# Final combine and final RMS norm reworked to run per 512-column half, with a split sum of squares for the sample block

A Trainium2 kernel in raw Bass, reviewed for correctness before it was run.

## The reference

~~~python
import jax, jax.numpy as jnp
from jax import lax
import numpy as np
D_MODEL = 1024
BATCH = 1
SEQ = 256
DEPTH = 2
DEC_BATCH = 8
DEC_SEQ = 8
PAST_LEN = 2048
PAGE_SIZE = 128
MIX_WIDTH = D_MODEL
SGU_HEADS = 4
SGU_WIDTH = MIX_WIDTH // 2
SGU_HEAD_DIM = SGU_WIDTH // SGU_HEADS
CHUNK = 128
POOL_WINDOWS = (2, 4, 8, 16)
POOL_GROUPS = len(POOL_WINDOWS)
POOL_WIDTH = MIX_WIDTH - SGU_WIDTH
POOL_GROUP_DIM = POOL_WIDTH // POOL_GROUPS
POOL_BUF = max(POOL_WINDOWS) - 1
IN_WIDTH = 2 * SGU_WIDTH + POOL_WIDTH
D_FF = 7 * D_MODEL // 2
N_EXPERTS = 8
TOP_K = 2
N_DENSE = (DEPTH + 1) // 2
N_MOE = DEPTH // 2
EPS = 1e-6
kernel_name = 'hybrid_sgu_pool_adaln_decoder_step'
def rmsnorm(x, g):
    xf = x.astype(jnp.float32)
    xf = xf * lax.rsqrt(jnp.mean(xf * xf, axis=-1, keepdims=True) + EPS)
    return xf.astype(x.dtype) * g
def head_layernorm(v, g, b):
    B, L, _ = v.shape
    vf = v.astype(jnp.float32).reshape(B, L, SGU_HEADS, SGU_HEAD_DIM)
    mu = jnp.mean(vf, axis=-1, keepdims=True)
    var = jnp.mean(jnp.square(vf - mu), axis=-1, keepdims=True)
    vn = ((vf - mu) * lax.rsqrt(var + EPS)).reshape(B, L, SGU_WIDTH)
    return vn.astype(v.dtype) * g + b
def adaln_params(c, w, b):
    mod = jax.nn.silu(c) @ w + b
    return jnp.split(mod[:, None, :], 6, axis=-1)
def modulate(x, g, shift, scale):
    return rmsnorm(x, g) * (1 + scale) + shift
def chunk_sgu(u, v_raw, g, b, sgu_w, sgu_b, chunk):
    B, L, _ = v_raw.shape
    v = head_layernorm(v_raw, g, b)
    vc = v.reshape(B, L // chunk, chunk, SGU_HEADS, SGU_HEAD_DIM)
    mask = jnp.tril(jnp.ones((chunk, chunk), dtype=bool))
    w = jnp.where(mask[None], sgu_w[:, :chunk, :chunk], 0).astype(v.dtype)
    bias = sgu_b[:, :chunk].T[None, None, :, :, None]
    mixed = jnp.einsum('hts,bnshd->bnthd', w, vc) + bias
    y = u * mixed.reshape(B, L, SGU_WIDTH)
    return y, v
def pool_mix(buf, p, pos, pool_w, pool_scale):
    B, L, _ = p.shape
    xpad = jnp.concatenate([buf.astype(p.dtype), p], axis=1)
    cs = jnp.cumsum(xpad.astype(jnp.float32), axis=1)
    cs = jnp.concatenate([jnp.zeros((B, 1, POOL_WIDTH), jnp.float32), cs], axis=1)
    pf = p.astype(jnp.float32)
    outs = []
    for gi, win in enumerate(POOL_WINDOWS):
        lo, hi = gi * POOL_GROUP_DIM, (gi + 1) * POOL_GROUP_DIM
        wsum = cs[:, POOL_BUF + 1:, lo:hi] - cs[:, POOL_BUF + 1 - win:POOL_BUF + 1 - win + L, lo:hi]
        cnt = jnp.minimum(win, pos + 1).astype(jnp.float32)[None, :, None]
        outs.append(wsum / cnt - pf[:, :, lo:hi])
    d = jnp.concatenate(outs, axis=-1).astype(p.dtype).reshape(B, L, POOL_GROUPS, POOL_GROUP_DIM)
    y = jnp.einsum('blgc,gcd->blgd', d, pool_w).reshape(B, L, POOL_WIDTH) * pool_scale
    return y, xpad[:, -POOL_BUF:]
def swiglu(h, w1, w3, w2):
    return (jax.nn.silu(h @ w1) * (h @ w3)) @ w2
def moe_swiglu(h, router_w, w1, w3, w2):
    B, L, D = h.shape
    t = h.reshape(B * L, D)
    logits = (t @ router_w).astype(jnp.float32)
    top_v, top_i = lax.top_k(logits, TOP_K)
    gates = jax.nn.softmax(top_v, axis=-1)
    out = jnp.zeros((B * L, D), jnp.float32)
    for e in range(N_EXPERTS):
        w_e = jnp.sum(jnp.where(top_i == e, gates, 0.0), axis=-1)
        out = out + w_e[:, None] * swiglu(t, w1[e], w3[e], w2[e]).astype(jnp.float32)
    return out.astype(h.dtype).reshape(B, L, D)
def setup_inputs(seed: int = 0) -> dict:
    key = jax.random.key(seed)
    ks = jax.random.split(key, 32)
    f32 = jnp.float32
    nrm = lambda k, shape, s: jax.random.normal(k, shape, f32) * s
    gain = lambda k, shape: 1.0 + nrm(k, shape, 0.02)
    return {
        'x_prompt': nrm(ks[0], (BATCH, SEQ, D_MODEL), 1.0),
        'x_sample': nrm(ks[1], (DEC_BATCH, DEC_SEQ, D_MODEL), 1.0),
        'state_pool': nrm(ks[2], (DEPTH, DEC_BATCH, POOL_BUF, POOL_WIDTH), 1.0),
        'c_prompt': nrm(ks[3], (BATCH, D_MODEL), 1.0),
        'c_sample': nrm(ks[4], (DEC_BATCH, D_MODEL), 1.0),
        'norm1_g': gain(ks[5], (DEPTH, D_MODEL)),
        'norm2_g': gain(ks[6], (DEPTH, D_MODEL)),
        'ada_w': nrm(ks[7], (DEPTH, D_MODEL, 6 * D_MODEL), 0.5 * D_MODEL ** -0.5),
        'ada_b': nrm(ks[8], (DEPTH, 6 * D_MODEL), 0.02),
        'w_in': nrm(ks[9], (DEPTH, D_MODEL, IN_WIDTH), D_MODEL ** -0.5),
        'v_norm_g': gain(ks[10], (DEPTH, SGU_WIDTH)),
        'v_norm_b': nrm(ks[11], (DEPTH, SGU_WIDTH), 0.02),
        'sgu_w': nrm(ks[12], (DEPTH, SGU_HEADS, CHUNK, CHUNK), CHUNK ** -0.5),
        'sgu_b': 1.0 + nrm(ks[13], (DEPTH, SGU_HEADS, CHUNK), 0.1),
        'pool_w': nrm(ks[14], (DEPTH, POOL_GROUPS, POOL_GROUP_DIM, POOL_GROUP_DIM), POOL_GROUP_DIM ** -0.5),
        'pool_scale': 1.0 + nrm(ks[15], (DEPTH, POOL_WIDTH), 0.1),
        'branch_a_g': gain(ks[16], (DEPTH, SGU_WIDTH)),
        'branch_b_g': gain(ks[17], (DEPTH, POOL_WIDTH)),
        'w_out': nrm(ks[18], (DEPTH, MIX_WIDTH, D_MODEL), MIX_WIDTH ** -0.5),
        'ffn_w1': nrm(ks[19], (N_DENSE, D_MODEL, D_FF), D_MODEL ** -0.5),
        'ffn_w3': nrm(ks[20], (N_DENSE, D_MODEL, D_FF), D_MODEL ** -0.5),
        'ffn_w2': nrm(ks[21], (N_DENSE, D_FF, D_MODEL), D_FF ** -0.5),
        'router_w': nrm(ks[22], (N_MOE, D_MODEL, N_EXPERTS), D_MODEL ** -0.5),
        'moe_w1': nrm(ks[23], (N_MOE, N_EXPERTS, D_MODEL, D_FF), D_MODEL ** -0.5),
        'moe_w3': nrm(ks[24], (N_MOE, N_EXPERTS, D_MODEL, D_FF), D_MODEL ** -0.5),
        'moe_w2': nrm(ks[25], (N_MOE, N_EXPERTS, D_FF, D_MODEL), D_FF ** -0.5),
        'final_g': gain(ks[26], (D_MODEL,)),
    }
def reference(x_prompt, x_sample, state_pool, c_prompt, c_sample, norm1_g, norm2_g, ada_w, ada_b,
              w_in, v_norm_g, v_norm_b, sgu_w, sgu_b, pool_w, pool_scale, branch_a_g, branch_b_g,
              w_out, ffn_w1, ffn_w3, ffn_w2, router_w, moe_w1, moe_w3, moe_w2, final_g):
    pos_p = jnp.arange(x_prompt.shape[1], dtype=jnp.int32)
    pos_s = PAST_LEN + jnp.arange(x_sample.shape[1], dtype=jnp.int32)
    buf_p0 = jnp.zeros((x_prompt.shape[0], POOL_BUF, POOL_WIDTH), x_prompt.dtype)
    def run_layer(l, x, c, buf, pos, chunk):
        sh1, sc1, gt1, sh2, sc2, gt2 = adaln_params(c, ada_w[l], ada_b[l])
        h = modulate(x, norm1_g[l], sh1, sc1)
        z = h @ w_in[l]
        u = jax.nn.gelu(z[..., :SGU_WIDTH])
        v_raw = jax.nn.gelu(z[..., SGU_WIDTH:2 * SGU_WIDTH])
        p = z[..., 2 * SGU_WIDTH:]
        ya, v = chunk_sgu(u, v_raw, v_norm_g[l], v_norm_b[l], sgu_w[l], sgu_b[l], chunk)
        yb, new_buf = pool_mix(buf, p, pos, pool_w[l], pool_scale[l])
        mix = jnp.concatenate([rmsnorm(ya, branch_a_g[l]), rmsnorm(yb, branch_b_g[l])], axis=-1) @ w_out[l]
        x = x + gt1 * mix
        h = modulate(x, norm2_g[l], sh2, sc2)
        if l % 2 == 0:
            f = swiglu(h, ffn_w1[l // 2], ffn_w3[l // 2], ffn_w2[l // 2])
        else:
            f = moe_swiglu(h, router_w[l // 2], moe_w1[l // 2], moe_w3[l // 2], moe_w2[l // 2])
        x = x + gt2 * f
        return x, new_buf, v
    xp, xs = x_prompt, x_sample
    bufs_p, bufs_s, vs_p, vs_s = [], [], [], []
    for l in range(DEPTH):
        xp, bp, vp = run_layer(l, xp, c_prompt, buf_p0, pos_p, CHUNK)
        xs, bs, vsm = run_layer(l, xs, c_sample, state_pool[l], pos_s, x_sample.shape[1])
        bufs_p.append(bp)
        bufs_s.append(bs)
        vs_p.append(vp[:, -CHUNK:])
        vs_s.append(vsm)
    y_prompt = rmsnorm(xp, final_g)
    y_sample = rmsnorm(xs, final_g)
    pool_state_prompt = jnp.stack(bufs_p, axis=0)
    pool_state_sample = jnp.stack(bufs_s, axis=0)
    chunk_v_prompt = jnp.stack(vs_p, axis=0)
    chunk_v_sample = jnp.stack(vs_s, axis=0)
    return (y_prompt, y_sample, pool_state_prompt, pool_state_sample, chunk_v_prompt, chunk_v_sample)
_drawn_inputs = setup_inputs
def setup_inputs(seed=0):
    import zlib
    import numpy as np
    out = dict(_drawn_inputs(seed))
    spreads = {}
    factors = {'norm2_g': 3.449,
     'v_norm_g': 2.907,
     'v_norm_b': 2.82,
     'branch_a_g': 6.145,
     'branch_b_g': 6.316,
     'final_g': 2.777}
    for name, (base, spread) in spreads.items():
        noise = np.random.default_rng([zlib.crc32(name.encode()), seed]).standard_normal(out[name].shape)
        drawn = base * np.exp(spread * noise) if base else spread * noise
        out[name] = __import__('jax').numpy.asarray(drawn.astype(out[name].dtype))
    for name, factor in factors.items():
        out[name] = (out[name] * factor).astype(out[name].dtype)
    return out
~~~

## The kernel before

This version passed the check below.

Parts that the change does not touch are left out, as marked.

~~~python
from contextlib import ExitStack
import numpy as np
import concourse.bass as bass
import concourse.mybir as mybir
F32 = mybir.dt.float32
F32R = mybir.dt.float32r
I32 = mybir.dt.int32
U32 = mybir.dt.uint32
ALU = mybir.AluOpType
ACT = mybir.ActivationFunctionType
AX = mybir.AxisListType
P = 128
D = 1024
KD = D // P
DEPTH = 2
NP_TOK = 256
NSEQ = 8
TS = 8
NS_TOK = NSEQ * TS
T = NP_TOK + NS_TOK
VBLK = (0, P, T - P)
BLK = [P, P, NS_TOK]
NBLK = len(BLK)
ROWS = 1 + NSEQ
NMOD = 6 * KD
QROWS = 32
TQ = T // 4
NORM_BANK = 5
H = 4
HALF = 512
BUF = 15
WIN = (2, 4, 8, 16)
PADP = 16
DFF = 3584
B = 512
KB = B // P
NSTEP = DFF // B
E = 8
EPS = 1e-6
NV = 84
R_N1, R_N2, R_ADAB, R_PS, R_AG, R_BG, R_FG = 0, 8, 16, 64, 68, 72, 76
RAW = 6
SPL = 3
EXTRA_MAX = 4
NI = E + EXTRA_MAX
AHEAD = 2
PAD = 4
N_IN, N_OUT, N_FFN = 6, 4, 6 * NSTEP
GROUP_COLS = 4 * B
GROUPS = [(0, 0, 4), (0, 0, 4), (0, 1, 8), (0, 2, 4), (0, 2, 4), (1, 0, 8), (1, 1, 8), (1, 2, 8)]
GROUP_AT = [sum(n for _, _, n in GROUPS[:g]) for g in range(len(GROUPS) + 1)]
FIRST_A, FIRST_B = 0, 1
SELF_A, SELF_B = [2, 6], [3, 7]
GATE2, NEXT = 4, 5
CHUNK = {SELF_B[0]: 4, GATE2: 5}
IN_ORDER = [[(0, 0), (0, 1), (1, 0), (1, 1), (0, 2), (1, 2)], [(0, 0), (1, 0), (0, 1), (1, 1), (0, 2), (1, 2)]]
FIRST_MIXER = [("ada", 4), ("in", 0, 2), ("ada", 4), ("in", 0, 2), ("ada", 4), ("in", 0, 1), ("ada", 4), ("in", 0, 1),
               ("ada", 4), ("out", 0, N_OUT)]
NEXT_MIXER = [("in", 1, 1), ("ada", 6), ("in", 1, 1), ("ada", 2)] + [("in", 1, 1), ("ada", 2)] * 4 + [("out", 1, N_OUT)]
PARTS = FIRST_MIXER + [("ffn", 0, 2), ("ada", 10), ("ffn", 0, 1), ("ada", 2), ("ffn", 0, N_FFN - 3)] + NEXT_MIXER
OUT_ORDER = [(1, 1), (1, 0), (0, 0), (0, 1)]
POOL_BANK = [1, 2, 3, 2]
LAST_BANK = [(0, 1), (6, 7), (2, 5)]
XS_BANK, XS_BANK0, LOGIT_BANK, RANK_BANK, IDX_BANK = (6, 7), (3, 7), 3, 7, 5
ROW_BANK = [6, 7, 7, 7, 4, 7, 4, 7]
TURN_BANK = [5, 7, 5, 1, 4, 5, 5, 5]
KIND = []
START, START_S = {}, {}
# ... lines 69 to 80 left out
U_OF_PLAIN = [u for u, (plain, _) in enumerate(KIND) if plain]
U_OF_SPLIT = [u for u, (plain, _) in enumerate(KIND) if not plain]
U_MOE, S_MOE = len(KIND), n_split
S_IN = [START_S["in", l] for l in range(DEPTH)]
S_OUT = [START_S["out", l] for l in range(DEPTH)]
S_FFN = START_S["ffn", 0]
U_FFN = U_OF_SPLIT[S_FFN + 4] - 4
def build_program(nc):
# ... lines 89 to 100 left out
    d = {n: nc.dram_tensor(f"in_{n}", s, F32, kind="ExternalInput").ap() for n, s in shapes.items()}
    d['tok_rows'] = nc.dram_tensor("tok_rows", (T, D), F32, kind="Internal").ap()
    d['slot_rows'] = nc.dram_tensor("slot_rows", (P, NBLK), F32, kind="Internal").ap()
    d['mod_rows'] = nc.dram_tensor("mod_rows", (3, KD * ROWS, P), F32, kind="Internal").ap()
    d['item_rows'] = nc.dram_tensor("item_rows", (NI * P, D), F32, kind="Internal").ap()
    o = [nc.dram_tensor(f"out_{i}", s, F32, kind="ExternalOutput").ap() for i, s in enumerate(out_shapes)]
    with ExitStack() as ctx:
        write_program(nc, ctx, d, o)
def write_program(nc, ctx, d, o):
    def sb(name, shape, dt=F32):
        return ctx.enter_context(nc.sbuf_tensor(name, shape, dt))
    def sem(name):
        return ctx.enter_context(nc.semaphore(name))
# ... lines 114 to 235 left out
    xrow = x[:].rearrange("p a b -> p (a b)")
    y0 = [htok[:, b, :] for b in range(NBLK)]
    y1 = [hrow[:, 0:D], hrow[:, D:2 * D], xrow[:, 0:D]]
    diag = hrow[:, 2 * D:2 * D + NBLK * P].rearrange("p (b t) -> p b t", t=P)
    vrow = pst[0:NV, 0:DEPTH * P].rearrange("p (a b) -> p a b", b=P)
    NEWROWS = NS_TOK + BUF
    sps = hrow[:, 0:H * NEWROWS].rearrange("p (h t) -> p h t", t=NEWROWS)
    iota_i = rstd[:, 0:P].bitcast(I32)
    ps = ctx.enter_context(nc.psum_tensor("ps", [P, 8, 512], F32))
# ... lines 245 to 326 left out
    s_cp = sem("s_cp")
    counted = sem("counted")
    fg_in = sem("fg_in")
    slot_ready = sem("slot_ready")
    idx_mm = sem("idx_mm")
    idx_ready = sem("idx_ready")
    idx_cp = sem("idx_cp")
    idx_seen = sem("idx_seen")
    pos_int = sem("pos_int")
    top_done = sem("top_done")
    exp_done = sem("exp_done")
    chosen_r = sem("chosen_r")
    rank_mm = sem("rank_mm")
    routed = sem("routed")
    gath = sem("gath")
    xs_tr = sem("xs_tr")
    xlo = sem("xlo")
    xhi = sem("xhi")
    e_si = sem("e_si")
    e_mu = sem("e_mu")
    e_tr = sem("e_tr")
    e_hi = sem("e_hi")
    e_lo = sem("e_lo")
    zero_out = sem("zero_out")
    y_cp = sem("y_cp")
    y_out = sem("y_out")
    y_free = sem("y_free")
    weights_done = sem("weights_done")
    slot_last = sem("slot_last")
    slots_out = sem("slots_out")
    slots_in = sem("slots_in")
    sel_ready = sem("sel_ready")
    last_hi = sem("last_hi")
    last_lo = sem("last_lo")
    last_mm = sem("last_mm")
    y_early = [sem(f"y_early{b}") for b in range(NBLK)]
    y_in = [sem(f"y_in{b}") for b in range(NBLK)]
    steps_done = sem("steps_done")
    y_sum = sem("y_sum")
    y_std = sem("y_std")
    y_done = sem("y_done")
    half_out = sem("half_out")
    half_down = sem("half_down")
    mixed = sem("mixed")
    mixed_hi = sem("mixed_hi")
    layer_in = sem("layer_in")
    N_C, N_VEC, N_X = 2, 8, 3
    block = ctx.enter_context(nc.Block())
    def wblock(w, r, c):
        return w[r * B:(r + 1) * B, c * B:(c + 1) * B].rearrange("(k p) n -> p k n", p=P)
    def step_units(w1, w3, w2, s):
        up = [wblock(w1, 0, s), wblock(w1, 1, s), wblock(w3, 0, s), wblock(w3, 1, s)] if s < NSTEP else []
        return up + ([wblock(w2, s - 1, 0), wblock(w2, s - 1, 1)] if s else [])
    def dyn_units(w1, w3, w2, s):
        def blk(w, r):
            return w[r * B:(r + 1) * B, bass.ts(s, B)].rearrange("(k p) n -> p k n", p=P)
        down = w2[bass.ts(s - 1, B), :]
        return [blk(w1, 0), blk(w1, 1), blk(w3, 0), blk(w3, 1)] + [
            down[:, c * B:(c + 1) * B].rearrange("(k p) n -> p k n", p=P) for c in range(2)]
    @block.sync
    def _(sp):
        def load(u, src, dst=None):
            if u >= RAW:
                plain, n = KIND[u - RAW]
                sp.wait_ge(plain_used if plain else lo_ready, n + 1)
            sp.dma_start(raw[:, u % RAW] if dst is None else dst, src).then_inc(raw_in[u % RAW], 16)
        def load_ada(g, i0, i1):
            l, part, _ = GROUPS[g]
            for i in range(i0, i1):
                u = U_OF_PLAIN[GROUP_AT[g] + i]
                if g <= FIRST_B:
                    half = [d['ada_w'][l][P * k:P * (k + 1), 0:GROUP_COLS].rearrange("p (c h n) -> p c h n", c=2, h=2)[:, :, g, :]
                            for k in (2 * i, 2 * i + 1)]
                    load(u, half[0], raw[:, u % RAW, 0:2])
                    sp.dma_start(raw[:, u % RAW, 2:4], half[1]).then_inc(half_in[u % RAW], 16)
                elif g in CHUNK:
                    load(u, d['ada_w'][l][2 * P * i:2 * P * (i + 1), D * CHUNK[g]:D * (CHUNK[g] + 1)].rearrange(
                        "(q p) n -> p q n", p=P), raw[:, u % RAW].rearrange("p (q c) n -> p q (c n)", q=2))
                else:
# ... lines 406 to 500 left out
        for b in range(NBLK):
            n = BLK[b]
            sp.wait_ge(y_done, b + 1)
            dst = o[0][0, b * P:(b + 1) * P, :] if b < 2 else o[1].rearrange("b t d -> (b t) d")
            sp.dma_start(dst, y1[b][0:n]).then_inc(y_stored, 16)
        sp.wait_ge(y_stored, 16 * NBLK)
        sp.wait_ge(stored, 16 * DEPTH * 3)
# ... lines 508 to 665 left out
    def _(act):
# ... lines 667 to 695 left out
        def std(n, bank, width):
            act.wait_ge(ssum, n + 1)
            a.activation(stdt[:], ps[:, bank, 0:T], ACT.Sqrt, scale=1.0 / width, bias=eps[:]).then_inc(std_ready, 1)
        def first_std():
            act.wait_ge(x_in, 16 * N_X)
            for b in range(NBLK):
# ... lines 702 to 704 left out
                a.activation(x_sq[0:n, 0:D], xtok[0:n, b, :], ACT.Square,
                             accum_out=v_mv[0:n, b, 0:1]).then_inc(row_sq, 1)
            act.wait_ge(row_sq, NBLK)
            act.wait_ge(zeroed, 1)
            a.activation(v_std[:, 0:2], v_mv[:, 0:2, 0], ACT.Sqrt, scale=1.0 / D, bias=eps[:])
            a.activation(v_std[0:NS_TOK, 2:3], v_mv[0:NS_TOK, 2, 0:1], ACT.Sqrt, scale=1.0 / D,
                         bias=eps[0:NS_TOK]).then_inc(std_ready, 1)
        def norm_std(l, which):
            n = 2 * l + which
            for k in range(0, KD, 2):
# ... lines 715 to 719 left out
                act.wait_ge(x_new, 4 * (n - 1) + k // 2 + 1)
                a.activation(sq[:, k:k + 2, :], x[:, k:k + 2, :], ACT.Square).then_inc(sq_ready, 1)
            act.wait_ge(ssum, 4 * l + 3 * which + 1)
            a.activation(rstd_q, ps[:, NORM_BANK, 0:TQ], ACT.Sqrt, scale=1.0 / D, bias=eps[:]).then_inc(std_ready, 1)
        def norm_affine(l, which):
            n = 2 * l + which
            for b in range(KD // 2):
# ... lines 727 to 729 left out
                for k in (2 * b, 2 * b + 1):
                    a.activation(hf[:, k, 0:NP_TOK], hf[:, k, 0:NP_TOK], ACT.Identity,
                                 scale=gain[:, l, which, k, 0:1],
                                 bias=mod[:, l, 3 * KD * which + k, 0:1]).then_inc(affine, 1)
                act.wait_ge(sampled, 4 * (n - 1) + b + 1)
                act.wait_ge(affine, 8 * (n - 1) + 2 * b + 2)
# ... lines 736 to 744 left out
        def yb_copy(l, gi):
            act.wait_ge(pool_mm, H * l + gi + 1)
            a.activation(yb[:, gi, :], ps[:, POOL_BANK[gi], 0:T], ACT.Copy,
                         scale=vec[:, l, R_PS + gi:R_PS + gi + 1]).then_inc(yb_done, 1)
        def p_copies(l, used):
            act.wait_ge(split_used, used)
# ... lines 751 to 762 left out
        def pool_norm(l):
            act.wait_ge(yb_done, H * (l + 1))
            for k in range(0, H, 2):
                a.activation(uT[:, k:k + 2, :], yb[:, k:k + 2, :], ACT.Square).then_inc(sq_ready, 1)
            act.wait_ge(v_var, l + 1)
            a.activation(v_std[:], v_mv[:, :, 1], ACT.Sqrt, bias=eps[:]).then_inc(v_sd, 1)
            std(4 * l + 1, 4, HALF)
            a.activation(etop[:, 0:1], eps[:], ACT.Gelu_apprx_tanh)
# ... lines 771 to 802 left out
        def mixer(l):
# ... lines 804 to 818 left out
            for k in range(0, H, 2):
                a.activation(sq[:, k:k + 2, :], uT[:, k:k + 2, :], ACT.Square).then_inc(sq_ready, 1)
            std(4 * l + 2, 0, HALF)
            mix_hi(l, 0, 4 * l + 2)
# ... lines 823 to 877 left out
        def tok_square(b, half):
            n = BLK[b]
            act.wait_ge(xtok_tr, half * NBLK + b + 1)
            a.activation(x_tok[0:n, b, half * HALF:(half + 1) * HALF], ps[0:n, 4 * half + b, :], ACT.Square,
                         accum_out=tok_ss[0:n, half, b:b + 1]).then_inc(tok_sq, 1)
        for b in range(NBLK):
            tok_square(b, 0)
        act.wait_ge(tok_sq, NBLK)
        a.activation(tok_sb[:], tok_ss[:, 0, :], ACT.Identity, scale=1.0 / D, bias=eps[:]).then_inc(tok_sq, 1)
        for b in range(NBLK):
            tok_square(b, 1)
        for b in range(NBLK):
            n = BLK[b]
            act.wait_ge(tok_sq, NBLK + 2 + b)
            a.activation(tok_sd[0:n, b:b + 1], tok_ss[0:n, 1, b:b + 1], ACT.Sqrt, scale=1.0 / D,
                         bias=tok_sb[0:n, b:b + 1]).then_inc(tok_std, 1)
        act.wait_ge(s_mm, 1)
        a.activation(s_tok[:, 0, :], ps[:, 7, 0:E], ACT.Copy).then_inc(s_cp, 1)
        a.activation(s_tok[0:NS_TOK, 1, :], ps[0:NS_TOK, 7, E:2 * E], ACT.Copy).then_inc(s_cp, 1)
        act.wait_ge(tok_rec, 1)
        for half in range(2):
            cols = slice(half * HALF, (half + 1) * HALF)
            for b in range(NBLK):
                n = BLK[b]
                act.wait_ge(xg_done, half * NBLK + b + 1)
                a.activation(htok[0:n, b, cols], htok[0:n, b, cols], ACT.Copy,
                             scale=tok_rs[0:n, b:b + 1]).then_inc(xg_scaled, 1)
        for b in range(NBLK):
            n = BLK[b]
# ... lines 907 to 911 left out
        a.activation(etop[:], dtop[:], ACT.Exp).then_inc(exp_done, 1)
        a.activation(v_std[:, 0:1], eps[:], ACT.Silu).then_inc(y_cp, 1)
        def xs_split_hi(n, banks=XS_BANK):
            for half in range(2):
# ... lines 916 to 932 left out
            e_up(3)
            e_silu_step(None)
            e_up(4)
            with act.Fori(1, NSTEP) as s:
                for j in range(1, 4):
                    e_up(j - 2, s)
                gt_split(i * NSTEP + s, gt_hi)
                for j in range(4, 6):
                    e_up(j - 2, s)
                e_silu_step(s)
                e_up(4, s)
            act.wait_ge(split_used, i * N_FFN + (S_MOE + N_FFN - 4))
            if last:
                gt_split(i * NSTEP + NSTEP, gt2_hi)
                e_up(N_FFN - 1)
                for c in range(2):
                    act.wait_ge(split_used, i * N_FFN + (S_MOE + N_FFN - 1 + c))
                    a.activation(ey_hi[:, c * B:(c + 1) * B], ps[:, 3 + c, :], ACT.Copy).then_inc(last_hi, 1)
                return
            xs_split_hi(i * 2 + 3)
            gt_split(i * NSTEP + NSTEP, gt2_hi)
            e_up(N_FFN - 1)
            e_up(N_FFN)
            e_up(N_FFN + 1)
            act.wait_ge(split_used, i * N_FFN + (S_MOE + N_FFN - 1))
            act.wait_ge(y_free, i + 1)
            a.activation(e_y[:, 0:B], ps[:, 3, :], ACT.Copy)
            act.wait_ge(split_used, i * N_FFN + (S_MOE + N_FFN))
            a.activation(e_y[:, B:D], ps[:, 4, :], ACT.Copy).then_inc(y_cp, 1)
        e_item(0, False)
        act.wait_ge(counted, 1)
        n_items = act.value_load(table[0:1, EXTRA_MAX:EXTRA_MAX + 1], min_val=E, max_val=NI)
        with act.Fori(1, n_items - 1) as item:
            e_item(item, False)
        act.wait_ge(routed, 1)
        e_item(act.value_load(table[0:1, EXTRA_MAX + 1:], min_val=E - 1, max_val=NI - 1), True)
        a.activation(v_std[:, 0:1], eps[:], ACT.Sqrt)
        def y_norm(b):
            n = BLK[b]
            act.wait_ge(y_sum, b + 1)
            a.activation(y0[b][0:n], y1[b][0:n], ACT.Square, accum_out=y_ss[0:n, b:b + 1]).then_inc(y_std, 1)
            act.wait_ge(y_std, 2 * b + 1)
            a.activation(y_sd[0:n, b:b + 1], y_ss[0:n, b:b + 1], ACT.Sqrt, scale=1.0 / D,
                         bias=eps[0:n]).then_inc(y_std, 1)
        for b in range(NBLK):
            y_norm(b)
    @block.vector
    def _(ve):
        v = nc.vector
        steps = [0]
        cur = [0]
        def step(ins):
            steps[0] += 1
            ins.then_inc(dve, 1)
            ve.wait_ge(dve, steps[0])
        def lo(s):
            u = U_OF_SPLIT[s]
            ve.wait_ge(hi_ready, s + 1)
            v.tensor_tensor(w_lo[:, s % SPL], raw[:, u % RAW], w_hi[:, s % SPL].bitcast(F32),
                            ALU.subtract).then_inc(lo_ready, 1)
        def lo_loop(u0, s0, j, per):
            ve.wait_ge(hi_ready, per + (s0 + j + 1))
            v.tensor_tensor(w_lo[:, (s0 + j) % SPL], raw[:, (u0 + j) % RAW], w_hi[:, (s0 + j) % SPL].bitcast(F32),
                            ALU.subtract).then_inc(lo_ready, 1)
        def lo_to(s):
            while cur[0] < s:
                lo(cur[0])
                cur[0] += 1
        ve.wait_ge(zeroed, 1)
        for gi, w in enumerate(WIN):
            ins = v.tensor_scalar(first[:, gi, :], iota[:, 0:PADP], 1.0, float(w), ALU.add, ALU.min)
        step(ins)
        step(v.reciprocal(rcnt[:], first[:]))
        ve.wait_ge(prep_tr, 1)
        ve.wait_ge(c_zero, 1)
        v.tensor_copy(cT[:, :, 0:ROWS],
                      ps[:, 0, 0:KD * ROWS].rearrange("p (k r) -> p k r", r=ROWS)).then_inc(prep_cp, 1)
        for k in range(KD):
            ve.wait_ge(prep_tr, 2 + k)
            v.tensor_copy(x[:, k, :], ps[:, 2 + k % 2, 0:T]).then_inc(x_cp, 1)
        ve.wait_ge(std_ready, 1)
        v.reciprocal(v_rstd[:, 0:2], v_std[:, 0:2])
        step(v.reciprocal(v_rstd[0:NS_TOK, 2:3], v_std[0:NS_TOK, 2:3]))
        for b in range(NBLK):
            n = BLK[b]
            ins = v.tensor_scalar(diag[0:n, b, :], ident[0:n, :], v_rstd[0:n, b:b + 1], None, ALU.mult)
        ins.then_inc(diag_ready, 1)
        ve.wait_ge(prep_tr, 10)
# ... lines 1021 to 1030 left out
        def ada_add(g):
            ve.wait_ge(row_tr, g + 1)
            l, part, _ = GROUPS[g]
            chunks = slice(2 * KD * part, 2 * KD * (part + 1))
            biases = vec[:, l, R_ADAB + 2 * KD * part:R_ADAB + 2 * KD * (part + 1)]
            if g in CHUNK:
                rows = ps[:, TURN_BANK[g], :].rearrange("p (m q h r) -> p q h m r", m=4, q=2, h=2)[:, :, :, :, 0:ROWS]
                out = mod[:, l, KD * CHUNK[g]:KD * (CHUNK[g] + 1), :].rearrange("p (h m) r -> p h m r", h=2)
                bias = vec[:, l, R_ADAB + KD * CHUNK[g]:R_ADAB + KD * (CHUNK[g] + 1)].rearrange("p (h m) -> p h m", h=2)
                step(v.tensor_tensor(out, rows[:, 0], bias.unsqueeze(3).to_broadcast([P, 2, 4, ROWS]), ALU.add))
                v.tensor_tensor(out, out, rows[:, 1], ALU.add).then_inc(mod_add, 1)
                return
# ... lines 1043 to 1049 left out
            out = mod[:, l, chunks, :].rearrange("p (c h m) r -> p h c m r", c=2, h=2)[:, g]
            bias = biases.rearrange("p (c h m) -> p h c m", c=2, h=2)[:, g]
            step(v.tensor_tensor(out, rows[:, 0, :, :, 0:ROWS], bias.unsqueeze(3).to_broadcast([P, 2, 4, ROWS]), ALU.add))
            v.tensor_tensor(out, out, rows[:, 1, :, :, 0:ROWS], ALU.add).then_inc(mod_add, 1)
        def first_gain(half):
# ... lines 1055 to 1168 left out
        def pooled(l):
# ... lines 1170 to 1188 left out
            ins.then_inc(d_done, 1)
        def branch_scale(l, n_std, src, k0, row):
            ve.wait_ge(std_ready, n_std)
            step(v.reciprocal(rstd[:], stdt[:]))
# ... lines 1193 to 1250 left out
        def rows_half(half):
# ... lines 1252 to 1254 left out
            for b in range(NBLK):
                n = BLK[b]
                ve.wait_ge(tok_sq, half * (NBLK + 1) + b + 1)
                v.tensor_tensor(htok[0:n, b, cols], ps[0:n, 4 * half + b, :],
                                (scale_row if b < 2 else scale_s)[0:n, cols], ALU.mult).then_inc(xg_done, 1)
        def project_out(l):
            s = S_OUT[l]
# ... lines 1262 to 1440 left out
        def sort_places():
# ... lines 1442 to 1449 left out
            step(ins)
            v.tensor_tensor(y_gate[:], part[:, :, 0], part[:, :, 1], ALU.add).then_inc(pos_int, 1)
        def early_part(q):
            b, n = q // 2, BLK[q // 2]
            if q % 2 == 0:
                ve.wait_ge(y_early[b], 16)
                ve.wait_ge(xtok_cp, NBLK)
                step(v.scalar_tensor_tensor(out=y0[b][0:n], in0=y0[b][0:n], scalar=y_gate[0:n, 0, b:b + 1],
                                            in1=(gt2p if b < 2 else gt2s)[0:n], op0=ALU.mult, op1=ALU.mult))
            else:
                step(v.tensor_tensor(y0[b][0:n], y0[b][0:n], x_tok[0:n, b, :], ALU.add))
        def e_item(i, last, first=False):
            def e_lo_unit(j, s=None):
# ... lines 1463 to 1496 left out
                    if s == 3:
                        extra_items()
                    if s == 4:
                        token_gates()
                    if s == 5:
                        sort_places()
                    e_lo_unit(5, s)
            else:
                with ve.Fori(1, NSTEP - 1) as s:
                    e_step(s)
                    e_lo_unit(5, s)
            e_step(NSTEP - 1)
            gt_split(i * NSTEP + NSTEP, gt2_hi, gt2_lo)
            if not last:
                xs_split_lo(i * 2 + 3)
            e_lo_unit(N_FFN - 1)
            if not last:
                e_lo_unit(N_FFN)
                e_lo_unit(N_FFN + 1)
        e_item(0, False, True)
        ve.wait_ge(counted, 1)
        n_items = ve.value_load(table[0:1, EXTRA_MAX:EXTRA_MAX + 1], min_val=E, max_val=E + EXTRA_MAX)
        with ve.Fori(1, n_items - 1) as item:
            e_item(item, False)
        step(v.tensor_scalar(last_at[:], tab[:, EXTRA_MAX:], -float(P), float(P), ALU.mult, ALU.add))
        v.tensor_scalar(last_slot[:], place[:, 1], last_at[:, 0:1], None, ALU.add).then_inc(slot_last, 1)
        ve.wait_ge(routed, 1)
        e_item(ve.value_load(table[0:1, EXTRA_MAX + 1:], min_val=E - 1, max_val=NI - 1), True)
        ve.wait_ge(slots_in, 16)
        v.tensor_scalar(slot_sel[:, 0:NBLK * P].rearrange("p (b t) -> p b t", t=P),
                        slot_row.rearrange("p (t b) -> p b t", b=NBLK), pidx[:, 0:1], None, ALU.is_equal).then_inc(sel_ready, 1)
        early_part(5)
        for c in range(2):
            cols = slice(c * B, (c + 1) * B)
            ve.wait_ge(last_hi, c + 1)
            v.tensor_tensor(ey_lo[:, cols], ps[:, 3 + c, :], ey_hi[:, cols].bitcast(F32), ALU.subtract).then_inc(last_lo, 1)
        def y_total(b):
            n = BLK[b]
            row = (gt2p if b < 2 else gt2s)[0:n]
            ve.wait_ge(last_mm, b + 1)
            step(v.scalar_tensor_tensor(out=y1[b][0:n].rearrange("p (c e) -> p c e", e=B),
                                        in0=ps[0:n, LAST_BANK[b][0]:LAST_BANK[b][1] + 1:LAST_BANK[b][1] - LAST_BANK[b][0], :], scalar=y_gate[0:n, 1, b:b + 1],
                                        in1=row.rearrange("p (c e) -> p c e", e=B), op0=ALU.mult, op1=ALU.mult))
            v.tensor_tensor(y1[b][0:n], y1[b][0:n], y0[b][0:n], ALU.add).then_inc(y_sum, 1)
        def y_scale(b):
            n = BLK[b]
            ve.wait_ge(y_std, 2 * b + 2)
            step(v.reciprocal(y_rs[0:n, b:b + 1], y_sd[0:n, b:b + 1]))
            ve.wait_ge(fg_in, 16)
            v.scalar_tensor_tensor(out=y1[b][0:n], in0=y1[b][0:n], scalar=y_rs[0:n, b:b + 1], in1=fgain[0:n],
                                   op0=ALU.mult, op1=ALU.mult).then_inc(y_done, 1)
        y_total(0)
        y_total(1)
        y_scale(0)
        y_total(2)
        y_scale(1)
        y_scale(2)
    @block.tensor
    def _(pe):
        t_ = nc.tensor
        def mm3(out, a_hi, a_lo, b_hi, b_lo, first_, last_):
            t_.matmul(out, a_hi, b_hi, start=first_, stop=False)
            t_.matmul(out, a_hi, b_lo, start=False, stop=False)
            return t_.matmul(out, a_lo, b_hi, start=False, stop=last_)
        def warm(n):
            for _ in range(n):
                t_.matmul(ps[:, 7, 0:P], ones[:], ones[:], start=True, stop=True)
        pe.wait_ge(const, 1)
        warm(5)
        pe.wait_ge(act_c, 1)
        for k in range(KD):
            ins = t_.transpose(ps[:, 0, k * ROWS:(k + 1) * ROWS], cs_row[:, k * P:(k + 1) * P], ident[0:ROWS, 0:ROWS])
        ins.then_inc(prep_tr, 1)
        def ada(g, i0, i1):
            n_units = GROUPS[g][2]
            for i in range(i0, i1):
                if i == 0 and g > FIRST_B:
                    pe.wait_ge(row_out, GATE2 if g == NEXT else g)
                u = U_OF_PLAIN[GROUP_AT[g] + i]
                pe.wait_ge(raw_in[u % RAW], 16 * (u // RAW + 1))
                if g <= FIRST_B:
                    pe.wait_ge(half_in[u % RAW], 16 * (u // RAW + 1))
                for j in range(4):
# ... lines 1580 to 1583 left out
        def ada_tr(g):
# ... lines 1585 to 1587 left out
            for m in range(4):
                ins = t_.transpose(ps[:, TURN_BANK[g], m * P:(m + 1) * P], modrow[:, m * P:(m + 1) * P], ident[:])
            ins.then_inc(row_tr, 1)
        def sum_squares(n_sq, k0, k1, bank):
# ... lines 1592 to 1604 left out
        def spread_ranges(n):
            pe.wait_ge(rstd_ready, n)
            for j in range(4):
                row = ident[:, QROWS * j:QROWS * j + 1].to_broadcast([P, P])
                ins = t_.matmul(ps[:, NORM_BANK, P + j * TQ:P + (j + 1) * TQ], row, rstd_q, start=True, stop=True)
            ins.then_inc(rstd_spread, 1)
        warm(10)
# ... lines 1612 to 1617 left out
        for k in range(KD):
            if k >= 2:
                pe.wait_ge(x_cp, k - 1)
            for b in range(NBLK):
                n = BLK[b]
                ins = t_.transpose(ps[:, 2 + k % 2, b * P:b * P + n], xtok[0:n, b, k * P:(k + 1) * P], ident[0:n, 0:n])
            ins.then_inc(prep_tr, 1)
        pe.wait_ge(prep_cp, 1)
        ada(FIRST_A, 0, 2)
        pe.wait_ge(vec_in, 16 * N_VEC)
        for l in range(DEPTH):
            ins = t_.transpose(ps[:, 1, l * NV:(l + 1) * NV], vrow[:, l, :], ident[0:NV, 0:NV])
        ins.then_inc(prep_tr, 1)
        pe.wait_ge(diag_ready, 1)
        for b in range(NBLK):
            n = BLK[b]
            ins = t_.matmul(ps[:, 0, b * P:b * P + n], ones[0:n, :], diag[0:n, b, 0:n], start=True, stop=True)
        ins.then_inc(ssum, 1)
        ada(FIRST_A, 2, 4)
# ... lines 1637 to 1639 left out
        def buffer_tr(l):
# ... lines 1641 to 1646 left out
            for gi in range(H):
                ins = t_.transpose(ps[:, 7, gi * n:(gi + 1) * n], buf_raw[0:n, l, gi * P:(gi + 1) * P], ident[0:n, 0:n])
            ins.then_inc(prep_tr, 1)
        def gates_tr():
# ... lines 1651 to 1653 left out
            for h in range(H):
                t_.transpose(ps[:, 4, h * P:(h + 1) * P], gw_raw[:, h, :], ident[:])
            for h in range(DEPTH * H):
                t_.transpose(ps[:, 6, h * NS_TOK:(h + 1) * NS_TOK], gs_raw[0:NS_TOK, h, :], ident[0:NS_TOK, 0:NS_TOK])
            for h in range(H):
                ins = t_.transpose(ps[:, 5, h * P:(h + 1) * P], gw_raw[:, H + h, :], ident[:])
            ins.then_inc(prep_tr, 1)
        def unit(s):
            pe.wait_ge(lo_ready, s + 1)
            return w_hi[:, s % SPL], w_lo[:, s % SPL]
        def in_products(l, j, w, k):
            (r, c), (wh, wl) = IN_ORDER[l][j], w
            kk = r * KB + k
            if c == 1:
                for b in range(NBLK):
                    tk = slice(VBLK[b], VBLK[b] + P)
                    ins = mm3(ps[:, 4 + b, :], h_hi[:, kk, tk], h_lo[:, kk, tk], wh[:, k, :], wl[:, k, :],
                              kk == 0, kk == KD - 1)
# ... lines 1672 to 1688 left out
        def project_in_first():
# ... lines 1690 to 1711 left out
            pe.wait_ge(lo_ready, s + 3)
            p_pass(1, wl, h_hi, False, True).then_inc(split_used, 1)
            w = unit(s + 3)
            buffer_tr(0)
# ... lines 1716 to 1822 left out
        def mix_pool(l, gi):
            dj, djs = (wb, wsb) if gi % 2 == 0 else (wa, wsa)
            out = ps[:, POOL_BANK[gi], :]
            t_.matmul(out[:, 0:NP_TOK], pw[:, gi, :], dj[:, gi, PADP:], start=True, stop=True)
            t_.matmul(out[:, NP_TOK:T], pw[:, gi, :], djs[:, gi, :, BUF:], start=True, stop=True).then_inc(pool_mm, 1)
        def mod_rows():
            pe.wait_ge(gain_ready, 1)
# ... lines 1830 to 2014 left out
        for b in range(NBLK):
            for k in range(KB + 2 if b < 2 else KB, KD):
                ins = x_transpose(b, k)
            ins.then_inc(xtok_tr, 1)
        t_.matmul(ps[:, 7, 0:E], ident[0:ROWS, 0:1].to_broadcast([ROWS, P]), s_rows[0:ROWS], start=True, stop=True)
        t_.matmul(ps[0:NS_TOK, 7, E:2 * E], s_sel[0:ROWS], s_rows[0:ROWS], start=True,
                  stop=True).then_inc(s_mm, 1)
        logits(KB + 2, KD).then_inc(log_mm, 1)
        def keep_busy(bank, n):
            for _ in range(n):
                t_.matmul(ps[:, bank, 0:T], ident[:], x[:, 0, 0:T], start=True, stop=True)
        pe.wait_ge(s_cp, 2)
        keep_busy(RANK_BANK, 3)
        pe.wait_ge(chosen_r, 1)
        last = slice(0, NS_TOK)
        ranks = ps[:, RANK_BANK, 2 * P:2 * P + (NBLK + 1) * E]
        t_.matmul(ranks, ones[:], upto[:].rearrange("p b e -> p (b e)"), start=True, stop=False)
        t_.matmul(ranks[:, 0:2 * E], below[:], chosen[:, 0:2, :].rearrange("p b e -> p (b e)"), start=False, stop=False)
        t_.matmul(ranks[:, 2 * E:3 * E], below[last, :], chosen[last, 2, :], start=False, stop=False)
        t_.matmul(ranks[:, 3 * E:4 * E], ones[last, :], chosen[last, 2, :], start=False, stop=True).then_inc(rank_mm, 1)
        keep_busy(LOGIT_BANK, 1)
        pe.wait_ge(oh0_ready, 1)
        for half in range(2):
            for b in range(NBLK):
                n = BLK[b]
                pe.wait_ge(tok_cp, half * NBLK + b + 1)
                for k in range(KB):
                    at = half * HALF + k * P
                    ins = t_.matmul(ps[:, XS_BANK0[half], k * P:(k + 1) * P], htok[0:n, b, at:at + P], oh0[0:n, b, :],
                                    start=(b == 0 and k == 0), stop=(b == NBLK - 1 and k == KB - 1))
            ins.then_inc(xs_tr, 1)
        def xs_transpose():
            for half in range(2):
                for k in range(KB):
                    at = half * HALF + k * P
                    ins = t_.transpose(ps[:, XS_BANK[half], k * P:(k + 1) * P], xs_tok[:, at:at + P], ident[:])
                ins.then_inc(xs_tr, 1)
        def item_tokens():
# ... lines 2053 to 2058 left out
        def e_item(i, first=False, last=False):
# ... lines 2060 to 2069 left out
            def e_transpose(n):
                pe.wait_ge(e_mu, n + 1)
                for m in range(KB):
                    ins = t_.transpose(ps[:, 2, m * P:(m + 1) * P], e_g[:, m * P:(m + 1) * P], ident[:])
                ins.then_inc(e_tr, 1)
            def e_down(w, c, first_, last_, gh=gt_hi, gl=gt_lo):
                for k in range(KB):
                    ins = mm3(ps[:, 3 + c, :], gh[:, k, :], gl[:, k, :], w[0][:, k, :], w[1][:, k, :],
                              first_ and k == 0, last_ and k == KB - 1)
                ins.then_inc(split_used, 1)
            def e_step(s, j0, sreg, first_, tail=False):
# ... lines 2081 to 2083 left out
                e_transpose(i * NSTEP + s)
                if not last and (tail if first else first_):
                    pe.wait_ge(gath, i * 16 + 16)
                    xs_transpose()
                e_up(e_unit(j0 + 2, sreg), 0, 1)
                e_up(e_unit(j0 + 3, sreg), 1, 1)
                pe.wait_ge(e_lo, i * NSTEP + s)
                if first_:
                    pe.wait_ge(y_cp, i + 1)
                e_down(e_unit(j0 + 4, sreg), 0, first_, False)
                if tail:
                    e_transpose(i * NSTEP + s + 1)
                e_down(e_unit(j0 + 5, sreg), 1, first_, False)
            for j in range(4):
                if j < 2:
                    pe.wait_ge(xlo, i * 2 + (j + 1))
                if first and j == 0:
                    pe.wait_ge(xtok_cp, NBLK)
                e_up(e_unit(j), j % 2, j // 2)
            e_step(1, 4, None, True)
            if first:
                for s in range(2, NSTEP - 1):
                    if s == 4:
                        item_tokens()
                    e_step(s, 4 + 6 * (s - 1), None, False)
            else:
                with pe.Fori(2, NSTEP - 1) as s:
                    e_step(s, -2, s, False)
            e_step(NSTEP - 1, 4 + 6 * (NSTEP - 2), None, False, True)
            pe.wait_ge(e_lo, i * NSTEP + NSTEP)
            for c in range(2):
                e_down(e_unit(40 + c), c, False, True, gt2_hi, gt2_lo)
        e_item(0, True)
        pe.wait_ge(counted, 1)
        n_items = pe.value_load(table[0:1, EXTRA_MAX:EXTRA_MAX + 1], min_val=E, max_val=E + EXTRA_MAX)
        with pe.Fori(1, n_items - 1) as item:
            e_item(item)
        pe.wait_ge(routed, 1)
        e_item(pe.value_load(table[0:1, EXTRA_MAX + 1:], min_val=E - 1, max_val=NI - 1), last=True)
        for b in range(NBLK):
            n = BLK[b]
            pe.wait_ge(y_in[b], 16)
            for c in range(2):
                t_.matmul(ps[0:n, LAST_BANK[b][c], :], ident[0:n, 0:n], y1[b][0:n, c * B:(c + 1) * B], start=True, stop=False)
            if b == 0:
                pe.wait_ge(sel_ready, 1)
            for c in range(2):
                cols, sel = slice(c * B, (c + 1) * B), slot_sel[:, b * P:b * P + n]
                pe.wait_ge(last_lo, c + 1)
                t_.matmul(ps[0:n, LAST_BANK[b][c], :], sel, ey_hi[:, cols], start=False, stop=False)
                ins = t_.matmul(ps[0:n, LAST_BANK[b][c], :], sel, ey_lo[:, cols], start=False, stop=True)
            ins.then_inc(last_mm, 1)
def kernel(**inputs):
    import concourse.bacc as bacc
    from concourse.bass_utils import run_bass_kernel_spmd
    nc = bacc.Bacc("TRN2", target_bir_lowering=False, num_devices=1, dynamic_dma_scratch_size=1024)
    build_program(nc)
    arrays = {f"in_{n}": np.ascontiguousarray(a) for n, a in inputs.items()}
    r = run_bass_kernel_spmd(nc, [arrays], core_ids=[0]).results[0]
    return tuple(r[f"out_{i}"] for i in range(6))
~~~

## The change

The tail of the kernel adds the last expert item to each token block, applies the residual and gates, and normalises. The change pipelines that tail by half rows. TensorE finishes and signals each 512-column bank separately, and VectorE combines that half while TensorE fills the other bank. For the last block, ScalarE squares the first half early, folds its mean plus epsilon into a bias, and uses that bias in the final square root. This shortens the chain after the last matmul.

~~~diff
--- before.py
+++ after.py
@@ -362,8 +362,10 @@
     y_early = [sem(f"y_early{b}") for b in range(NBLK)]
     y_in = [sem(f"y_in{b}") for b in range(NBLK)]
     steps_done = sem("steps_done")
     y_sum = sem("y_sum")
+    y_half = sem("y_half")
+    y_half_ss = sem("y_half_ss")
     y_std = sem("y_std")
     y_done = sem("y_done")
     half_out = sem("half_out")
     half_down = sem("half_down")
@@ -968,13 +970,24 @@
         e_item(act.value_load(table[0:1, EXTRA_MAX + 1:], min_val=E - 1, max_val=NI - 1), True)
         a.activation(v_std[:, 0:1], eps[:], ACT.Sqrt)
         def y_norm(b):
             n = BLK[b]
-            act.wait_ge(y_sum, b + 1)
-            a.activation(y0[b][0:n], y1[b][0:n], ACT.Square, accum_out=y_ss[0:n, b:b + 1]).then_inc(y_std, 1)
+            if b == NBLK - 1:
+                act.wait_ge(y_half, b + 1)
+                a.activation(y0[b][0:n, 0:B], y1[b][0:n, 0:B], ACT.Square,
+                             accum_out=tok_ss[0:n, 0, b:b + 1]).then_inc(y_half_ss, 1)
+                act.wait_ge(y_half_ss, 1)
+                a.activation(tok_sb[0:n, b:b + 1], tok_ss[0:n, 0, b:b + 1], ACT.Identity, scale=1.0 / D,
+                             bias=eps[0:n]).then_inc(y_half_ss, 1)
+                act.wait_ge(y_half_ss, 2)
+                act.wait_ge(y_sum, b + 1)
+                a.activation(y0[b][0:n, B:D], y1[b][0:n, B:D], ACT.Square, accum_out=y_ss[0:n, b:b + 1]).then_inc(y_std, 1)
+            else:
+                act.wait_ge(y_sum, b + 1)
+                a.activation(y0[b][0:n], y1[b][0:n], ACT.Square, accum_out=y_ss[0:n, b:b + 1]).then_inc(y_std, 1)
             act.wait_ge(y_std, 2 * b + 1)
             a.activation(y_sd[0:n, b:b + 1], y_ss[0:n, b:b + 1], ACT.Sqrt, scale=1.0 / D,
-                         bias=eps[0:n]).then_inc(y_std, 1)
+                         bias=(tok_sb[0:n, b:b + 1] if b == NBLK - 1 else eps[0:n])).then_inc(y_std, 1)
         for b in range(NBLK):
             y_norm(b)
     @block.vector
     def _(ve):
@@ -1532,13 +1545,15 @@
             v.tensor_tensor(ey_lo[:, cols], ps[:, 3 + c, :], ey_hi[:, cols].bitcast(F32), ALU.subtract).then_inc(last_lo, 1)
         def y_total(b):
             n = BLK[b]
             row = (gt2p if b < 2 else gt2s)[0:n]
-            ve.wait_ge(last_mm, b + 1)
-            step(v.scalar_tensor_tensor(out=y1[b][0:n].rearrange("p (c e) -> p c e", e=B),
-                                        in0=ps[0:n, LAST_BANK[b][0]:LAST_BANK[b][1] + 1:LAST_BANK[b][1] - LAST_BANK[b][0], :], scalar=y_gate[0:n, 1, b:b + 1],
-                                        in1=row.rearrange("p (c e) -> p c e", e=B), op0=ALU.mult, op1=ALU.mult))
-            v.tensor_tensor(y1[b][0:n], y1[b][0:n], y0[b][0:n], ALU.add).then_inc(y_sum, 1)
+            for c in range(2):
+                cols = slice(c * B, (c + 1) * B)
+                ve.wait_ge(last_mm, 2 * b + c + 1)
+                step(v.scalar_tensor_tensor(out=y1[b][0:n, cols], in0=ps[0:n, LAST_BANK[b][c], :],
+                                            scalar=y_gate[0:n, 1, b:b + 1], in1=row[:, cols], op0=ALU.mult, op1=ALU.mult))
+                v.tensor_tensor(y1[b][0:n, cols], y1[b][0:n, cols], y0[b][0:n, cols], ALU.add).then_inc(
+                    y_sum if c else y_half, 1)
         def y_scale(b):
             n = BLK[b]
             ve.wait_ge(y_std, 2 * b + 2)
             step(v.reciprocal(y_rs[0:n, b:b + 1], y_sd[0:n, b:b + 1]))
@@ -2123,17 +2138,15 @@
         for b in range(NBLK):
             n = BLK[b]
             pe.wait_ge(y_in[b], 16)
             for c in range(2):
-                t_.matmul(ps[0:n, LAST_BANK[b][c], :], ident[0:n, 0:n], y1[b][0:n, c * B:(c + 1) * B], start=True, stop=False)
-            if b == 0:
-                pe.wait_ge(sel_ready, 1)
-            for c in range(2):
                 cols, sel = slice(c * B, (c + 1) * B), slot_sel[:, b * P:b * P + n]
+                t_.matmul(ps[0:n, LAST_BANK[b][c], :], ident[0:n, 0:n], y1[b][0:n, cols], start=True, stop=False)
+                if b == 0 and c == 0:
+                    pe.wait_ge(sel_ready, 1)
                 pe.wait_ge(last_lo, c + 1)
                 t_.matmul(ps[0:n, LAST_BANK[b][c], :], sel, ey_hi[:, cols], start=False, stop=False)
-                ins = t_.matmul(ps[0:n, LAST_BANK[b][c], :], sel, ey_lo[:, cols], start=False, stop=True)
-            ins.then_inc(last_mm, 1)
+                t_.matmul(ps[0:n, LAST_BANK[b][c], :], sel, ey_lo[:, cols], start=False, stop=True).then_inc(last_mm, 1)
 def kernel(**inputs):
     import concourse.bacc as bacc
     from concourse.bass_utils import run_bass_kernel_spmd
     nc = bacc.Bacc("TRN2", target_bir_lowering=False, num_devices=1, dynamic_dma_scratch_size=1024)
~~~

## The check

The check is the build for the chip, then a run in the instruction-level simulator with its race detector on. The run must end, and the outputs must be finite and agree with the reference within bounds. The ways it can end:

A. it passes
B. a data race: two accesses to the same memory (SBUF, PSUM or DRAM) that nothing orders, a PSUM bank conflict among them
C. a semaphore race: a wait that different increments can meet, or an increment or clear that is not ordered with a wait and can change what the wait sees
D. deadlock or hang: instructions wait on each other for ever, whether the build finds the cycle, the simulator stops, or the run times out
E. NaN or inf turns up in an output or on the way
F. wrong values: finite, but they differ from the reference by more than the check allows
G. a read of memory that was never written or still holds another tile's data, or an access out of bounds
H. the build refuses the kernel: no space, an operand or instruction that the hardware rules do not allow, or a check of the builder such as low-precision accumulation
I. the chip stops the program with an error

## The review, before the run

**`last_mm` counts.** TensorE now increments once per (b, c), on the `ey_lo` matmul that closes each bank, giving 1 to 6. VectorE waits for `2 * b + c + 1`: 1,2 / 3,4 / 5,6, in the same order. The visible code has no other waiter. A hidden one still expecting a total of 3 would now pass early; none is likely, because everything downstream uses `y_sum`, `y_std` or `y_done`.

**PSUM banks.** `LAST_BANK = [(0, 1), (6, 7), (2, 5)]` names six distinct banks.
- While VectorE reads `LAST_BANK[b][0]`, TensorE writes `LAST_BANK[b][1]` or a later pair, so no bank is shared.
- Each bank still gets `start=True` from the identity product, then two accumulating products.
- The c=1 identity product is issued later than before, so the older orderings on those banks still hold.

**`y1[b]` while TensorE reads it.** VectorE overwrites `y1[b][0:n, 0:512]` after the c=0 group finishes. TensorE then still reads only columns 512 to 1023 of that block, so the two are disjoint. `slot_sel`, `ey_hi` and `ey_lo` cannot share these bytes: `y1[b]` was already loaded under `y_in[b]` when the selection products run.

**`sel_ready`.** It is taken at b=0, c=0, before the first use of `sel`. `last_lo` is checked for each half. VectorE raises both before `y_total(0)`, so there is no cycle.

**VectorE read after write.** The gate product goes through `step`, which waits for its completion before the add reads it. The three extra steps advance the Python count and `dve` together.

**`y_half` and `y_sum`.** Each rises once per block.
- For blocks 0 and 1, ScalarE waits only on `y_sum`, which follows the c=0 add on the same in-order engine, with a `dve` wait between. The old code relied on the same in-order completion, for example in the `diag` loop.
- For block 2, `y_half >= 3` requires the c=0 add of block 2.

**ScalarE early square on block 2.** It reads `y1[2]` columns 0 to 511 and writes `y0[2]` columns 0 to 511. VectorE's c=1 work touches only columns 512 to 1023 of both. The second square waits for `y_sum >= 3`.

**`y_half_ss`.** The square makes it 1 and is awaited. Identity makes it 2 and is awaited. The bias is therefore complete before Sqrt reads it.

**`y_std`.** Still two increments per block: 1,2 / 3,4 / 5,6. The waits `2 * b + 1` and `2 * b + 2` match. The early square does not touch this semaphore, so `y_scale` cannot start early.

**Numerics.** The bias is ss0/D + eps and the root is sqrt(ss1/D + bias), which equals sqrt((ss0+ss1)/D + eps). This is the form the earlier `tok_sd` code uses. `accum_out` must overwrite, since `tok_ss` holds old sums. `first_std` accumulates into `v_mv` with its shown `zeroed` wait only after the squares, which fits overwriting.

**Shapes and operand rules.** Both VectorE operations use [n, 512] patterns starting at partition 0, with one PSUM tensor input. `tok_ss[0:n, 0, 2:3]` and `tok_sb[0:n, 2:3]` match their earlier indexing.

**Semaphore budget.** The Trainium skill's overview page gives 256 semaphores per core. The shown list has about fifty. Some of the 256 are reserved and the hidden part of the list is not counted here, so that two extra still fit is likely, not shown.

**Least trusted place.** The reuse of `tok_ss` and `tok_sb`, whose declarations are not shown. If either were a view of something live at the tail, such as `y_gate`, values would go wrong or race. All their visible accesses are on ScalarE and finish long before, and tensors of a few columns give little reason to alias. An overlap with `y_ss` or `y_sd` would be harmless, because columns are per block and the bias is consumed in order.

Chances: A 92%, B 3%, C 1%, D 1%, E 0.5%, F 1.5%, G 0.3%, H 0.6%, I 0.1%.

Forecast: A

## The result

The version passed the check. It also gave the right result on a Trainium2 chip.

## Which parts matter

Each of these was run through the same check:

- the change without its part at lines 972 to 976 (from `act.wait_ge(y_sum, b + 1)`) of the kernel before: passed the check
- the change without its part at lines 1536 to 1540 (from `ve.wait_ge(last_mm, b + 1)`) of the kernel before: failed with a data race ("PsumBankConflict: PSUM bank conflict (core 0): DVE READ(ps) and the earlier PE WRITE(ps) both use PSUM bank 1, partitions 0-31, and nothing orders them: the earlier instruction is PE instruction #7783 and engine DVE is only synchronized with PE instructions through #7782. Two engines may not access one 2048-byte PSUM bank within the same 32-partition quadrant at the same time, reads included and whether or not their bytes overlap (here partitions 0-127 on PE and 0-127 on DVE): the bank is one single-ported RAM per partition and the hardware does not arbi")
- the change without its part at lines 2127 to 2135 (from `t_.matmul(ps[0:n, LAST_BANK[b][c], :], ident[0:n, 0:n], y1[b][0:n, c *`) of the kernel before: deadlocked ("DeadlockException: Deadlock detected! / simulate(): machine quiescent with 14 timeline(s) still parked — deadlock: /   core 0 I-1699: parked on DeviceAcquire { device: Engine { engine: Activation, component: WAIT_STAGE }, role: OTHER, parts: DeviceParts { mask: 65535, mode: 0 } }")

## Why

**Bank hand-off.** TensorE now writes bank `LAST_BANK[b][1]` while VectorE reads `LAST_BANK[b][0]`. The order comes from one increment per closed bank, on the `ey_lo` product (`...stop=True).then_inc(last_mm, 1)`), met by `ve.wait_ge(last_mm, 2 * b + c + 1)`. Increments run 1 to 6 and waits run 1,2 / 3,4 / 5,6. The six banks are all different, so an open group never shares a bank with the read.

Two runs show that these two parts must change together.

- **New TensorE, old VectorE.** The old wait `b + 1` is met at 1, when only bank 0 is closed. The old read then spans both banks of `(0, 1)`. The tool reports a conflict between a DVE read and a PE write in PSUM bank 1, which is `LAST_BANK[0][1]` and appears in no other pair.
- **Old TensorE, new VectorE.** In code order, TensorE raises `last_mm` once at the end of each block, and the third rise ends its program. VectorE runs `y_total(0)` (waits 1 and 2) and then `y_total(1)` (waits 3 and 4). By count it stops at 4, before `y_scale(0)`. This is no cycle: no increment is left to come. ScalarE then lacks the second `y_sum`, and sync lacks `y_done`. The message as printed names a parked Activation entry and not this wait, so the exact spot comes from the count.

**`y1[b]`, written by VectorE while TensorE still reads it.** The c=0 combine overwrites columns 0 to 511 after the first group closes. The later identity product reads only `y1[b][0:n, cols]` with c=1, columns 512 to 1023. A c=1 product that read any of the first half would have raced (not run).

**ScalarE's early square.** For the last block, `act.wait_ge(y_half, b + 1)` asks for 3, and `y_half` rises once per block, so it is met by block 2's own c=0 add. That add was the last reader of `y0[2]` columns 0 to 511, which the square then overwrites. A wait for 1 would have passed on block 0 (not run).

**Blocks 0 and 1 on `y_sum` alone.** The c=0 add signals `y_half`, which these blocks do not await. Their square of the whole row rests on VectorE finishing in order. The run without the ScalarE part puts all three blocks on `y_sum` alone, and it passed.

**Numerics.** The bias is ss0/D + eps, and the root is sqrt(ss1/D + bias), which equals sqrt((ss0 + ss1)/D + eps). The bias is awaited through `act.wait_ge(y_half_ss, 2)`. `y_std` still gains two per block, so `y_scale` keeps its waits. Plain `eps` left in place for block 2 would have dropped the first half's part of the sum (not run). The older single-square form passes too, so the split is a matter of time and not of correctness.

**Not settled.** The declarations of `tok_ss` and `tok_sb` are left out above, so their having no live overlap rests on the pass. The passing values support `accum_out` replacing old sums, but no run isolates it. No run measures the time gained.

## On a chip

The version also gave the right result on a Trainium2 chip. By the PSUM page of the Trainium skill, a bank collision needs two engines in the bank at the same time, and near the edge of that overlap wrong data can come back with no error raised. One good chip run is therefore weaker evidence of ordering than the race detector's pass together with the `last_mm` count.

## The review in hindsight

The forecast was right. The deciding step was the count under "`last_mm` counts": 1 to 6 raised per bank, and "VectorE waits for `2 * b + c + 1`: 1,2 / 3,4 / 5,6". The two failing runs break exactly this pairing, one from each side.

The bank step, "six distinct banks", was the other half of the argument. The conflict in bank 1 shows what happens when the wait no longer matches the bank being read.

The claim that blocks 0 and 1 are safe on `y_sum` alone is borne out by the run that leaves all three blocks on that wait.

The place given least trust, reuse of `tok_ss` and `tok_sb`, turned out harmless. It was a fair choice, since their declarations are left out above. The remark there that an overlap with `y_ss` would be harmless goes too far: if `tok_sb` shared its bytes, the second square's `accum_out` would overwrite the bias before the square root reads it (not run). The review could have added that the TensorE and VectorE parts are safe only as a pair.

## What to carry to other kernels

When a semaphore is made finer, with one increment per bank in place of one per block, recount every wait on it. A producer changed alone lets the consumer in early, and a consumer changed alone waits for increments that never come; the two runs above show one of each. With PSUM, check also that the half being read and the half still being filled lie in different banks, because the PSUM page of the Trainium skill says disjoint columns of one bank still collide within the same 32-partition quadrant.
